# A change to a kernel

A Trainium2 kernel in raw Bass. Each change is traced through the code before it is run; then its result is given, and at the end why.

## The inputs

From the reference program:

~~~python
D_MODEL = 1024
BATCH = 1
SEQ = 256
DEPTH = 1
HEAD_DIM = 128
N_HEADS_MOBA = 8
N_HEADS_GDN = 8
MOBA_WIDTH = N_HEADS_MOBA * HEAD_DIM
GDN_WIDTH = N_HEADS_GDN * HEAD_DIM
MOBA_BLOCK = 256
MOBA_TOPK = 3
MOBA_Q_CHUNK = 32
GDN_CHUNK = 64
CONV_WIDTH = 4
ROPE_THETA = 10000.0
D_FF = -(-8 * D_MODEL // (3 * 256)) * 256
PLE_DIM = 256
EPS = 1e-6
IN_SIZES = (MOBA_WIDTH, MOBA_WIDTH, MOBA_WIDTH, 3 * GDN_WIDTH, GDN_WIDTH,
            N_HEADS_GDN, N_HEADS_GDN, D_MODEL, D_MODEL)
IN_SPLITS = tuple(int(s) for s in np.cumsum(IN_SIZES)[:-1])
IN_WIDTH = int(sum(IN_SIZES))
MEM_LEN = 256
DA_HEADS = 4
DA_QK_DIM = 64
DA_V_DIM = 2 * DA_QK_DIM
DA_WIDTH = DA_HEADS * DA_V_DIM
QK_WIDTH = DA_HEADS * 2 * DA_QK_DIM
POOL_WINDOWS = (2, 4, 8, 16)
POOL_GROUPS = len(POOL_WINDOWS)
POOL_WIDTH = D_MODEL - DA_WIDTH
POOL_GROUP_DIM = POOL_WIDTH // POOL_GROUPS
MIX_WIDTH = DA_WIDTH + POOL_WIDTH
IN_WIDTH_2 = 2 * QK_WIDTH + DA_WIDTH + POOL_WIDTH
ROPE_THETA_2 = 500000.0
def setup_inputs(seed=0):
    out = dict(first_inputs(seed))
    for name, value in second_inputs(seed + 1).items():
        if name != "x":
            out[name + "_2"] = value
    return out
def setup_inputs(seed=0):
    import zlib
    import numpy as np
    out = dict(_drawn_inputs(seed))
    spreads = {}
    factors = {'g_mix_pre_2': 4.329,
     'lambda_q1_2': 8.0,
     'lambda_k1_2': 4.389,
     'lambda_q2_2': 3.741,
     'lambda_k2_2': 2.784,
     'g_subln_2': 8.0,
     'g_mix_post_2': 5.521,
     'g_x_pre_2': 6.352,
     'g_mem_2': 4.304,
     'g_x_post_2': 19.439,
     'g_ffn_pre_2': 12.866,
     'g_ffn_post_2': 31.523}
    for name, (base, spread) in spreads.items():
        noise = np.random.default_rng([zlib.crc32(name.encode()), seed]).standard_normal(out[name].shape)
        drawn = base * np.exp(spread * noise) if base else spread * noise
        out[name] = __import__('jax').numpy.asarray(drawn.astype(out[name].dtype))
    for name, factor in factors.items():
        out[name] = (out[name] * factor).astype(out[name].dtype)
    return out
~~~

## The kernel

This version passes the check below. Parts that the changes do not touch are left out, as marked.

~~~python
from contextlib import ExitStack
import numpy as np
import concourse.bass as bass
from concourse import mybir
F32 = mybir.dt.float32
F32R = mybir.dt.float32r
I32 = mybir.dt.int32
ALU = mybir.AluOpType
ACT = mybir.ActivationFunctionType
AX = mybir.AxisListType
P = 128
SEQ = 256
NT = SEQ // P
D = 1024
KD = D // P
HD = 128
# ... lines 17 to 19 left out
CONV = 4
# ... lines 21 to 28 left out
UNIT = 1024
# ... lines 30 to 68 left out
    def mark(self, *name):
        self.n += 1
        if name:
            self.names[name] = self.n
        return self.sem, 1
# ... lines 74 to 139 left out
    for step in SCHEDULE:
        if step in EMBEDDED:
# ... lines 142 to 147 left out
def build(nc, a, out, known):
# ... lines 149 to 154 left out
    for n, (step, j, _) in enumerate(UNITS):
# ... lines 156 to 162 left out
    SLOT, BEFORE = [], []
# ... lines 164 to 175 left out
    with ctx:
# ... lines 177 to 189 left out
        uH = place("uH", [P, KD, SEQ], F32R)
# ... lines 191 to 203 left out
        x0 = big("x0", 0, [P, NT, D])
# ... lines 205 to 219 left out
        xn0 = big("xn0", 60, [P, NT, D])
# ... lines 221 to 231 left out
        S = big("S", 72, [P, GH, HD])
# ... lines 233 to 300 left out
        rstd0 = tiny(2)
# ... lines 302 to 306 left out
        gain0 = cw[:, CONV * 24:]
# ... lines 308 to 334 left out
        Q = [ctx.enter_context(nc.psum_tensor(f"Q{n}", [P, 512], F32)) for n in range(4)]
        diff_banks = [[Q[0], Q[1], Q[2]], [Q[3], L[0], L[2]]]
        tensor_done, scalar_done, vector_done = sem("tensor_done"), sem("scalar_done"), sem("vector_done")
        w_landed = [sem(f"w_landed{n}") for n in range(RAW)]
        w_hi_there, w_lo_there, w_used = sem("w_hi_there"), sem("w_lo_there"), sem("w_used")
        PE = Done(tensor_done, known.get("pe"))
        AC = Done(scalar_done, known.get("act"))
        VE = Done(vector_done, known.get("dve"))
# ... lines 343 to 347 left out
        def fed(step, units=None):
# ... lines 349 to 363 left out
        def _(sp):
            for t in range(NT):
                sp.dma_start(x0[:, t, :], a["x"][0][t * P:(t + 1) * P, :]).then_inc(landed[f"x{t}"], 16)
# ... lines 367 to 377 left out
            for n in range(2 * NT):
                t, c = n // 2, n % 2
                cc = slice(c * 512, (c + 1) * 512)
                sp.wait_ge(*VE("out", n))
                sp.dma_start(out[0, t * P:(t + 1) * P, cc], h[:, t, cc]).then_inc(stored, 16)
            sp.wait_ge(stored, 2 * NT * 16)
        @block.gpsimd
        def _(pool):
            for n in range(len(UNITS)):
                pool.wait_ge(w_hi_there, n + 1)
                for half in range(2):
                    cc = slice(half * UNIT // 2, (half + 1) * UNIT // 2)
                    hi, lo = halves[SLOT[n]]
# ... lines 391 to 393 left out
        def _(pe):
# ... lines 395 to 399 left out
            def unit(n, k):
                hi, lo = halves[SLOT[n]]
# ... lines 402 to 471 left out
            def skewed_rows(step):
# ... lines 473 to 506 left out
                row_tail(step, uH, uL, KD, HEAD, 0)
                wait_low(source, 1, 1)
                row_tail(step, uH, uL, KD, KD - TAIL, 1, following(step))
# ... lines 510 to 536 left out
            inside = {("moba", 0, 0): ([L[2], L[3]], [VE(("conv", 0, 1), "taps done")]),
# ... lines 538 to 548 left out
                      ("proj_a",): (L, [AC(("gb", 1)), VE(("att", 1), "lo", 1)])}
# ... lines 550 to 560 left out
            def turn_tiles(step, src, tiles, ready):
                for j in tiles:
# ... lines 563 to 567 left out
                    last.then_inc(*PE.mark(step, "turned", j))
            def turn_half(source, t, half):
# ... lines 570 to 581 left out
                last.then_inc(*PE.mark(source, "turned", t, half))
            def wait_low(source, t, half):
                pe.wait_ge(*VE(source, "lo", t, half))
            def turn_embedding():
                pe.wait_ge(landed["p"], 16)
                pe.wait_ge(*VE(("mem",), "lo", 3))
# ... lines 588 to 590 left out
                last.then_inc(*PE.mark(("p",), "turned"))
            def embed():
                pe.wait_ge(*VE(("p",), "lo"))
# ... lines 594 to 602 left out
            def heads2(part):
                for pair in range(2):
# ... lines 605 to 610 left out
                    last.then_inc(*PE.mark(("heads2",), "turned", b))
# ... lines 612 to 628 left out
            def turn_probs(j, bank):
# ... lines 630 to 632 left out
                last.then_inc(*PE.mark(("probs",), "probs turned", j))
# ... lines 634 to 636 left out
            def cross_turn(t):
                for half in range(2):
# ... lines 639 to 643 left out
                    last.then_inc(*PE.mark(("cross",), "turned", t, half))
# ... lines 645 to 657 left out
            def cross_probs(t):
                step = ("cross",)
                for j in range(2):
# ... lines 661 to 665 left out
                    last.then_inc(*PE.mark(step, "probs turned", t, j))
# ... lines 667 to 678 left out
            def conv(gr, part, inside_=None):
# ... lines 680 to 686 left out
                if late:
                    for k in range(KD):
# ... lines 689 to 691 left out
                        for ct in (0, 2):
                            for half in (uH, uL):
                                mm(conv_bank(gr, part, ct), wH[:, k % 2, ct * P:(ct + 1) * P], half[:, k, :], start=k == 0 and half is uH, stop=False)
                    for k in range(KD):
# ... lines 696 to 698 left out
                        for ct in (0, 2):
                            mm(conv_bank(gr, part, ct), wL[:, k % 2, ct * P:(ct + 1) * P], uH[:, k, :], start=False, stop=k == KD - 1)
                for pair in range(1 if late else 0, 2):
                    for k in range(KD):
# ... lines 703 to 707 left out
                        for ct in (pair, pair + 2):
                            bank = conv_bank(gr, part, ct)
                            sH, sL = wH[:, k % 2, ct * P:(ct + 1) * P], wL[:, k % 2, ct * P:(ct + 1) * P]
                            mm(bank, sH, uH[:, k, :], start=k == 0, stop=False)
                            mm(bank, sH, uL[:, k, :], start=False, stop=False)
                            last = mm(bank, sL, uH[:, k, :], start=False, stop=k == KD - 1)
                        if pair == 1 and k % 2 == 1:
                            last.then_inc(w_used, 1)
            def warm(count):
                for i in range(count):
                    mm(Q[i % 2][:, 0:P], C[:, 0, 0:P], C[:, 0, P:SEQ], start=True, stop=True)
            def first_conv():
                step = ("conv", 0, 0)
# ... lines 721 to 729 stand in the diff
                    for k in (2 * j, 2 * j + 1):
                        for ct in range(4):
                            mm(conv_bank(0, 0, ct), wH[:, k % 2, ct * P:(ct + 1) * P], uL[:, k, :], start=False, stop=False)
                for j in range(4):
                    wH, wL = unit(n0 + j, 2)
                    pe.wait_ge(w_lo_there, n0 + j + 1)
                    for k in (2 * j, 2 * j + 1):
                        for ct in range(4):
                            last = mm(conv_bank(0, 0, ct), wL[:, k % 2, ct * P:(ct + 1) * P], uH[:, k, :], start=False, stop=k == KD - 1)
                    last.then_inc(w_used, 1)
            def last_outputs(gr):
                step = ("scan", gr)
                pe.wait_ge(*VE(step, "vn"))
                for i in range(GH):
# ... lines 744 to 746 left out
            for step in SCHEDULE:
                kind = step[0]
                if kind == "u":
                    n = CONV * 24 + KD
                    pe.wait_ge(*VE(step, "constant"))
                    warm(15)
                    pe.wait_ge(landed["ident"], 16)
                    pe.wait_ge(landed["cwr"], 16)
                    pe.wait_ge(landed["ln0"], 16)
                    turn(L[3][:, 0:n], cwr[0:n, :], ident[0:n, 0:n]).then_inc(*PE.mark(step, "taps"))
# ... lines 757 to 763 stand in the diff
                                last.then_inc(*PE.mark(step, "turned", j))
                elif step in INSIDE:
                    continue
                elif kind == "ba":
                    pe.wait_ge(*VE(("u",), "split"))
                    for k in range(KD):
                        mm(Q[0][0:16, 0:SEQ], baH[:, k, :], uH[:, k, :], start=k == 0, stop=False)
                        mm(Q[0][0:16, 0:SEQ], baH[:, k, :], uL[:, k, :], start=False, stop=False)
                        last = mm(Q[0][0:16, 0:SEQ], baL[:, k, :], uH[:, k, :], start=False, stop=k == KD - 1)
                    last.then_inc(*PE.mark(step))
                elif kind == "rates":
                    pe.wait_ge(*VE(("ba",), "turned"))
# ... lines 776 to 783 left out
                elif kind == "tok":
                    gr = step[1]
                    for part in range(3):
                        for t in range(NT):
# ... lines 788 to 797 left out
                            last.then_inc(*PE.mark(step, "turned", part, t))
# ... lines 799 to 814 left out
                elif kind == "feat":
# ... lines 816 to 821 left out
                    for b, (what, t) in enumerate(lots):
# ... lines 823 to 829 left out
                        last.then_inc(*PE.mark(step, "turned", b))
# ... lines 831 to 839 left out
                elif kind == "att":
                    gr = step[1]
                    for b in range(4):
# ... lines 843 to 848 left out
                        last.then_inc(*PE.mark(step, "turned", b))
# ... lines 850 to 860 left out
                    for b, j in enumerate((0, 1, 2)):
# ... lines 862 to 866 left out
                        last.then_inc(*PE.mark(step, "probs turned", b))
# ... lines 868 to 879 left out
                elif kind == "inv":
                    gr = step[1]
                    fill(step, 0)
                    diagonal = [slice(0, HALF), slice(HALF, P)]
# ... lines 884 to 891 left out
                    pe.wait_ge(*VE(("att", gr), "lo", 1))
# ... lines 893 to 895 left out
                    for l in range(1, LEVELS):
# ... lines 897 to 907 left out
                        if l > 1:
                            for t in range(NT):
                                turn_blocks(A[2 + t], T, t).then_inc(*PE.mark(step, "turned", l, t))
# ... lines 911 to 968 left out
                elif kind == "ffn":
# ... lines 970 to 979 left out
                    if c > 0:
                        prev = ("ffn", blk, c - 1)
                        pe.wait_ge(*VE(prev, "hidden", 1))
                        for j in range(2):
# ... lines 984 to 987 left out
                            last.then_inc(*PE.mark(prev, "turned", j))
                    for j in range(half, 2 * half):
                        column_unit(step, j, [L[1], L[3]] if c < 5 else [Q[1], Q[0]], n)
                elif kind == "down":
# ... lines 992 to 995 left out
                    for k in range(KF - TAIL):
                        if k == 1:
# ... lines 998 to 1001 left out
                            last.then_inc(*PE.mark(prev, "turned", 0))
                        elif k == 3 and blk == 1:
                            pe.wait_ge(*VE(prev, "lo", 0))
# ... lines 1005 to 1010 left out
                    pe.wait_ge(*VE(prev, "lo", 0))
                    for t in range(NT):
                        row_tail(step, hH, hL, KF, KF - TAIL, t, following(step) if t else None)
                elif kind == "in2":
# ... lines 1015 to 1017 left out
                    elif c == 3:
# ... lines 1019 to 1023 left out
                        turn(Q[3][:, 0:4], psr[:, :], ident[0:4, 0:4]).then_inc(*PE.mark(("pool",), "scale"))
                        heads2(0)
                    elif c == 2:
                        pe.wait_ge(*AC(("in2", 1), 1))
                        pe.wait_ge(*VE(("in2", 1), "rope", 1))
                        for j in range(4):
                            if j == 2:
                                pe.wait_ge(*VE(("pool",), "scale"))
# ... lines 1032 to 1042 left out
                elif kind == "diff":
                    pe.wait_ge(*AC(("heads2",), "heads", 3))
                    banks = diff_banks
                    for i in range(GH):
                        for m in range(2):
                            d = slice(64 * m, 64 * m + 64)
# ... lines 1049 to 1052 left out
                    for i in range(GH):
                        for m in range(2):
                            d = slice(64 * m, 64 * m + 64)
# ... lines 1056 to 1067 left out
                elif kind == "probs":
                    pe.wait_ge(*VE(("pool",), "lo", 3))
# ... lines 1070 to 1077 left out
                elif kind == "dnorm":
                    for j in range(4):
                        column_unit(("xkv", 2), j, [Q[0], Q[3]], sH=mH, sL=mL)
                    for t in range(NT):
# ... lines 1082 to 1084 left out
                        last.then_inc(*PE.mark(step, "turned", t))
                    pe.wait_ge(*AC(("xkv", 1), 1))
                    for j in range(KD - TAIL):
                        row_unit(("out2",), j, uH, uL, KD)
                elif kind == "out2":
                    for t in range(NT):
                        pe.wait_ge(*VE(("dnorm",), "lo", t))
                        row_tail(step, uH, uL, KD, KD - TAIL, t, following(step) if t else None)
# ... lines 1093 to 1104 left out
        def _(act):
            made = [0]
            copy, actf = nc.scalar.copy, nc.scalar.activation
            def split_up_to(n):
                while made[0] < min(n, len(UNITS)):
                    u = made[0]
                    act.wait_ge(w_landed[u % RAW], 16 * (u // RAW + 1))
                    if BEFORE[u] >= 0:
                        act.wait_ge(w_used, BEFORE[u] + 1)
                    opened = ENTRY.get(u)
                    if opened == SCAN:
                        act.wait_ge(*PE(("scan", 1), "o", 1))
                        act.wait_ge(*VE(("scan", 1), "sum", 1))
                    elif opened == GATE:
                        act.wait_ge(*VE(("e",), "e", 3))
                    elif opened == OUT:
                        act.wait_ge(*VE(("dnorm",), "da", 2 * GH - 1))
                    copy(halves[SLOT[u]][0], raw[:, u % RAW, :]).then_inc(w_hi_there, 1)
                    made[0] += 1
            def hi_wide(step, dst, tiles=range(4)):
                for j in tiles:
                    act.wait_ge(*PE(step, "turned", j))
                    copy(dst[:, 2 * j:2 * j + 2, :], Q[j][:].rearrange("p (k n) -> p k n", k=2)).then_inc(*AC.mark(step, "hi", j))
            def hi_half(step, t, half):
                act.wait_ge(*PE(step, "turned", t, half))
                copy(uH[:, 4 * half:4 * half + 4, t * P:(t + 1) * P], Q[2 * t + half][:].rearrange("p (k n) -> p k n", k=4)).then_inc(*AC.mark(step, "hi", t, half))
            def split_past(step, j):
                split_up_to(NUMBER[step, j] + 1 + SPLIT)
            def split_freed(step, j):
                split_up_to(FREED[NUMBER[step, j]])
# ... lines 1135 to 1144 left out
            def heads2(part):
                dst = dkT if part else dqT
                for pair in range(2):
                    b = 2 * part + pair
                    act.wait_ge(*PE(("heads2",), "turned", b))
                    actf(dst[:, 2 * pair:2 * pair + 2, :], Q[b][:].rearrange("p (h d) -> p h d", h=2), ACT.Copy,
                         scale=1.0 if part else 0.125).then_inc(*AC.mark(("heads2",), "heads", b))
            def cross_heads(t):
                act.wait_ge(*PE(("cross",), "turned", t, 1))
                actf(cqT[:, 4:8, t * P:(t + 1) * P], Q[1][:].rearrange("p (k n) -> p k n", k=4), ACT.Copy, scale=1.0 / 16).then_inc(*AC.mark(("cross",), "heads", t))
# ... lines 1155 to 1160 left out
            def cross_probs(t):
                for j in range(2):
                    act.wait_ge(*PE(("cross",), "probs turned", t, j))
                    copy(cpT[:, j, :, t * P:(t + 1) * P], Q[2 * t + j][:].rearrange("p (h d) -> p h d", h=GH)).then_inc(*AC.mark(("cross",), "probs", t, j))
            def cross_hi(t):
                for c in range(2):
                    act.wait_ge(*PE(("cross",), "out", t, c))
                    copy(uH[:, 4 * c:4 * c + 4, t * P:(t + 1) * P], Q[2 * t + c][:].rearrange("p (h d) -> p h d", h=4)).then_inc(*AC.mark(("cross",), "hi", t, c))
# ... lines 1169 to 1174 left out
            def row_sum(what, b):
# ... lines 1176 to 1178 left out
                cc = slice(c * 512, (c + 1) * 512)
                if what == "ple":
                    actf(L[b][:], L[b][:], ACT.Sigmoid).then_inc(*AC.mark(("norm", what), "gate", t, c))
                else:
                    actf(hg[:, t, cc], L[b][:], ACT.Square, scale=D ** -0.5, accum_out=ss[:, b:b + 1]).then_inc(*AC.mark(("norm", what), "ss", b))
# ... lines 1184 to 1214 left out
            def fill(step, i):
                split_up_to(FIRST[FILLING[step][0]] + i + SPLIT)
# ... lines 1217 to 1220 left out
            for step in SCHEDULE:
# ... lines 1222 to 1224 left out
                if kind in ("ba", "rates", "tri", "conv", "decay", "moba", "tok", "feat", "within", "att", "inv", "scan", "z", "ga", "gb"):
                    split_up_to(consumed + SPLIT - 1)
                if kind == "u":
                    act.wait_ge(*VE(step, "warm"))
                    actf(rt, rt, ACT.Square).then_inc(*AC.mark(step, "warm"))
                    for t in range(NT):
                        act.wait_ge(landed[f"x{t}"], 16)
                        actf(xn0[:, t, :], x0[:, t, :], ACT.Square, accum_out=ss[:, t:t + 1]).then_inc(*AC.mark(step, "ss", t))
                    load("table", table[:, P:], a["table"][:, P:])
                    act.wait_ge(*VE(step, "root", 0))
                    for half in range(2):
                        cc = slice(half * 512, (half + 1) * 512)
                        actf(xn0[:, 0, cc], x0[:, 0, cc], ACT.Copy, scale=rstd0[:, 0:1]).then_inc(*AC.mark(step, "scaled", 0, half))
                    split_up_to(1)
                    act.wait_ge(*VE(step, "root", 1))
                    actf(xn0[:, 1, 512:D], x0[:, 1, 512:D], ACT.Copy, scale=rstd0[:, 1:2]).then_inc(*AC.mark(step, "scaled", 1, 1))
                    for j in (1, 3):
# ... lines 1242 to 1249 stand in the diff
                    act.wait_ge(*VE(step, "ba"))
                    bav = ba.rearrange("p (t n) -> p t n", t=NT)
                    actf(beta.rearrange("p (t n) -> p t n", t=NT), bav[:, :, 0:8], ACT.Sigmoid).then_inc(*AC.mark(step, "beta"))
                    act.wait_ge(landed["alog"], 16)
                    actf(alog, alog, ACT.Exp).then_inc(*AC.mark(step, "alog"))
                    act.wait_ge(*VE(step, "abs"))
                    actf(Q[2][:, 0:16], Q[2][:, 0:16], ACT.Exp, scale=-1.0).then_inc(*AC.mark(step, "exp"))
                    act.wait_ge(*VE(step, "1+exp"))
                    actf(tB, Q[2][:, 0:16], ACT.Ln).then_inc(*AC.mark(step, "ln"))
                elif kind == "conv":
                    if step[2] > 0:
                        silu(step[1], step[2] - 1)
# ... lines 1262 to 1274 left out
                elif kind == "tok":
                    def token_major(part, t):
                        act.wait_ge(*PE(step, "turned", part, t))
# ... lines 1278 to 1310 left out
                elif kind == "feat":
# ... lines 1312 to 1314 left out
                    for b in range(7):
                        if b == 3:
                            fill(step, 1)
                        act.wait_ge(*PE(step, "turned", b))
# ... lines 1319 to 1321 left out
                elif kind == "att":
                    gr = step[1]
                    outs = [qTa[:, 0:2, :], qTa[:, 2:4, :], kTa[:, 0:2, :], kTa[:, 2:4, :]]
                    for b in range(4):
                        act.wait_ge(*PE(step, "turned", b))
                        actf(outs[b], Q[b][:].rearrange("p (h d) -> p h d", h=2), ACT.Copy,
                             scale=float(HD) ** -0.5 if b < 2 else 1.0).then_inc(*AC.mark(step, "heads", b))
# ... lines 1329 to 1340 left out
                    for b in range(3):
                        act.wait_ge(*PE(step, "probs turned", b))
                        copy(prT[:, :, b * P:(b + 1) * P], Q[b][:].rearrange("p (h d) -> p h d", h=GH)).then_inc(*AC.mark(step, "probs", b))
                    for b in range(2):
                        act.wait_ge(*PE(step, "out", b))
                        copy(yH[:, gr * GH + 2 * b:gr * GH + 2 * b + 2, :], Q[3 if b == 0 else 0][:].rearrange("p (h d) -> p h d", h=2)).then_inc(*AC.mark(step, "hi", b))
# ... lines 1347 to 1355 left out
                elif kind == "inv":
# ... lines 1357 to 1362 left out
                    for l in range(1, LEVELS):
                        fill(step, l)
                        if l > 1:
                            for t in range(NT):
                                act.wait_ge(*PE(step, "turned", l, t))
# ... lines 1368 to 1370 left out
                                else:
                                    for d in (slice(0, HALF), slice(HALF, P)):
# ... lines 1373 to 1414 left out
                elif kind == "down":
                    prev = ("ffn", step[1], 5)
                    if step[1] == 1:
# ... lines 1418 to 1420 left out
                        for j in range(4):
                            act.wait_ge(*PE(("mem",), "turned", j))
                            for i in range(2):
                                k = 2 * j + i
                                last = actf(mH[:, k, :], Q[j][:, i * SEQ:(i + 1) * SEQ], ACT.Copy, scale=lnm[:, k:k + 1])
                            last.then_inc(*AC.mark(("mem",), "hi", j))
                        split_past(step, 5)
                        act.wait_ge(*PE(("p",), "turned"))
                        copy(pH[:], Q[3][:].rearrange("p (k n) -> p k n", k=2)).then_inc(*AC.mark(("p",), "hi"))
                        split_past(step, 8)
                        act.wait_ge(*fed(("ple",)))
                        for b in range(4):
                            actf(xv[:, b // 2, b % 2 * 512:(b % 2 + 1) * 512], Q[b][:], ACT.Square, scale=D ** -0.5,
# ... lines 1434 to 1478 left out
                elif kind == "ffn":
# ... lines 1480 to 1488 left out
                    for t in range(NT):
                        gate = Q[t] if c == 1 else L[2 * t]
                        actf(sil[:, t, 0:n], gate[:, 0:n], ACT.Silu, scale=rstd_h[:, t:t + 1]).then_inc(*AC.mark(step, "silu", t))
# ... lines 1492 to 1495 left out
                    for c_ in todo:
# ... lines 1497 to 1503 left out
                        elif (blk, c) == (1, 3):
                            for t in range(NT):
                                act.wait_ge(*VE(("mem",), "rstd", t))
                                actf(mem[:, t, :], mem[:, t, :], ACT.Copy, scale=rstd_m[:, t:t + 1]).then_inc(*AC.mark(("mem",), "scaled", t))
                        for j in range(2 if c_ < 5 else 1):
                            act.wait_ge(*PE(prev, "turned", j))
                            bank = Q[2 * ((c_ + 1) % 2) + j]
                            copy(hH[:, 4 * c_ + 2 * j:4 * c_ + 2 * j + 2, :], bank[:].rearrange("p (k n) -> p k n", k=2)).then_inc(*AC.mark(prev, "hi", j))
                    split_up_to(FREED[consumed - 1] - 1)
                elif kind == "in2":
                    c = step[1]
                    def projected(t):
# ... lines 1516 to 1522 left out
                        actf(dst, src, ACT.Copy, scale=rstd_h[:, t:t + 1]).then_inc(*AC.mark(step, t))
                    if c == 0:
                        split_past(step, 1)
                        for t in range(NT):
                            act.wait_ge(*VE(("next", "ple"), "rstd", t))
                            cc = slice(t * ROPE2, (t + 1) * ROPE2)
                            actf(csr[:, cc], cs[:, cc], ACT.Copy, scale=rstd_h[:, t:t + 1])
                            actf(snr[:, cc], sn[:, cc], ACT.Copy, scale=rstd_h[:, t:t + 1])
# ... lines 1531 to 1555 left out
                elif kind == "diff":
# ... lines 1557 to 1567 left out
                    actf(floor, rs[:, 0:8], ACT.Square, scale=EPS ** 0.5).then_inc(*AC.mark(("dnorm",), "floor"))
                    act.wait_ge(landed["gsub"], 16)
                    actf(gsub[:], gsub[:], ACT.Copy, scale=1.0 - LAM_INIT).then_inc(*AC.mark(("dnorm",), "weights"))
                elif kind == "xkv":
                    c = step[1]
                    if c == 1:
                        for b in range(3):
                            act.wait_ge(*PE(("probs",), "probs turned", b))
# ... lines 1576 to 1579 left out
                elif kind == "pool":
                    act.wait_ge(*VE(step, "scale"))
                    for b in range(2):
                        act.wait_ge(*PE(step, "out", b))
                        for i in range(2):
                            gi = 2 * b + i
                            actf(uH[:, 4 + gi, :], Q[1 + b][:, i * SEQ:(i + 1) * SEQ], ACT.Copy, scale=psc[:, gi:gi + 1]).then_inc(*AC.mark(step, "hi", gi))
# ... lines 1587 to 1591 left out
                elif kind == "dnorm":
                    split_past(("xkv", 2), 3)
                    for t in range(NT):
                        act.wait_ge(*PE(step, "turned", t))
                        copy(uH[:, 0:4, t * P:(t + 1) * P], Q[1 + t][:].rearrange("p (k n) -> p k n", k=4)).then_inc(*AC.mark(step, "hi", t))
                    values_out(2, [Q[0], Q[3]])
                    split_freed(("out2",), KD - TAIL - 1)
                elif kind == "xq":
                    split_freed(step, KD - TAIL - 1)
                    def queries(t, c):
                        act.wait_ge(*(PE(step, "bank", 2 * t + c) if 2 * t + c < 3 else fed(step)))
                        actf(cq[:, t, c * 512:(c + 1) * 512], L[2 * t + c][:], ACT.Copy, scale=rstd_h[:, t:t + 1]).then_inc(*AC.mark(step, t, c))
# ... lines 1604 to 1630 left out
        def _(dve):
# ... lines 1632 to 1635 left out
            def vector_next(ins, *name):
                ins.then_inc(*VE.mark(*name))
                dve.wait_ge(vector_done, VE.n - 1)
# ... lines 1639 to 1642 left out
            def ts(out_, x_, s1, s2_, op0, op1, *name):
                if op1 is None:
                    v(V.tensor_scalar(out_, x_, s1, None, op0), *name)
                else:
                    v(V.tensor_scalar(out_, x_, s1, s2_, op0, op1), *name)
            def stt(out_, x_, s_, y_, op0, op1, *name):
                v(V.scalar_tensor_tensor(out=out_, in0=x_, scalar=s_, in1=y_, op0=op0, op1=op1), *name)
            def rsqrt(dst, src, *name, bank=None):
# ... lines 1651 to 1653 left out
                ts(y.bitcast(I32), src.bitcast(I32), -0.5, 1597463007.0, ALU.mult, ALU.add)
# ... lines 1655 to 1658 left out
            def rsqrt_one(dst, src, *name):
                y, t_, u_ = dst, rt[:, 0:1], rt[:, 1:2]
                ts(y.bitcast(I32), src.bitcast(I32), -0.5, ROOT_MAGIC, ALU.mult, ALU.add)
                ts(t_, y, src, y, ALU.mult, ALU.mult)
                ts(u_, t_, ROOT_CUBIC[0], t_, ALU.subtract, ALU.mult)
                ts(y, u_, ROOT_CUBIC[1], y, ALU.add, ALU.mult)
                ts(t_, y, src, y, ALU.mult, ALU.mult)
                ts(y, t_, ROOT_LAST, y, ALU.subtract, ALU.mult, *name)
            s2P, rqP, kbrP, qerP = Q[3][:, 64:80], Q[3][:, 80:96], Q[3][:, 96:104], Q[3][:, 104:108]
            def lo_half(step, t, half):
                dve.wait_ge(*AC(step, "hi", t, half))
                vector_next(V.tensor_tensor(uL[:, 4 * half:4 * half + 4, t * P:(t + 1) * P], heads(Q[2 * t + half]),
                                            uH[:, 4 * half:4 * half + 4, t * P:(t + 1) * P].bitcast(F32), ALU.subtract), step, "lo", t, half)
            def lo_wide(step, dH, dL, tiles=range(4)):
                for j in tiles:
                    dve.wait_ge(*AC(step, "hi", j))
                    tt(dL[:, 2 * j:2 * j + 2, :], Q[j][:].rearrange("p (k n) -> p k n", k=2), dH[:, 2 * j:2 * j + 2, :].bitcast(F32),
                       ALU.subtract, step, "lo", j)
            def heads(bank, n=GH):
                return bank[:].rearrange("p (h d) -> p h d", h=n)
            def mixed_probs(t):
                dve.wait_ge(*AC(("probs",), "exp", 1, t, 3))
                v(V.reciprocal(ri[:, t * GH:(t + 1) * GH], rs[:, 8 + t * GH:8 + (t + 1) * GH]))
                for i in range(GH):
                    n_ = t * GH + i
                    ts(ri[:, n_:n_ + 1], ri[:, n_:n_ + 1], rs[:, n_:n_ + 1], lam[:, 2:3], ALU.mult, ALU.mult)
                for i in range(GH):
# ... lines 1686 to 1690 left out
                    vector_next(V.scalar_tensor_tensor(out=p_, in0=q_, scalar=ri[:, n_:n_ + 1], in1=p_, op0=ALU.mult, op1=ALU.add),
# ... lines 1692 to 1696 left out
            def root(what, t):
                if RES[what][0]:
                    dve.wait_ge(*AC(("norm", what), "ss", 2 * t + 1))
                    ts(rv[:, t:t + 1], ss[:, 2 * t:2 * t + 1], ss[:, 2 * t + 1:2 * t + 2], EPS, ALU.add, ALU.add)
                    rsqrt_one(rstd_o[:, t:t + 1], rv[:, t:t + 1])
            def added(what, t, half):
                post, pre = RES[what]
                step = ("norm", what)
                b, cc = 2 * t + half, slice(half * 512, (half + 1) * 512)
                name = {"ffn1": (step, "next", t, half), "ffn2": ("out", b)}.get(what, ())
                to = L[b][:] if pre else h[:, t, cc]
                if post:
                    v(V.scalar_tensor_tensor(out=to, in0=L[b][:], scalar=rstd_o[:, t:t + 1], in1=h[:, t, cc],
                                             op0=ALU.mult, op1=ALU.add), *name)
                else:
                    dve.wait_ge(*AC(step, "gate", t, half))
                    v(V.tensor_tensor(L[b][:], L[b][:], e[:, t, cc], ALU.mult))
                    v(V.tensor_tensor(to, L[b][:], h[:, t, cc], ALU.add), *name)
            def scaled(what, t, half):
                if RES[what][1]:
                    b, cc = 2 * t + half, slice(half * 512, (half + 1) * 512)
                    v(V.tensor_tensor(hg[:, t, cc], L[b][:], gB[:, cc], ALU.mult), ("norm", what), "next", t, half)
            def row_root(what, t):
                if RES[what][1]:
                    dve.wait_ge(*AC(("next", what), "hss", t))
                    ts(rv[:, t:t + 1], ss[:, 4 + t:5 + t], 1.0 / D, EPS, ALU.mult, ALU.add)
                    rsqrt_one(rstd_h[:, t:t + 1], rv[:, t:t + 1], ("next", what), "rstd", t)
            def roped(step, t):
                _, gr, part = step
                if t == 0:
                    dve.wait_ge(*fed(step))
                    if gr == 1 and part == 0:
                        dve.wait_ge(*PE(("att", 0), "turned", 3))
# ... lines 1730 to 1739 left out
                tt(to.rearrange("p (h d) -> p h d", h=GH), src, z[:, t, gr * 512:(gr + 1) * 512].rearrange("p (h d) -> p h d", h=GH),
                   ALU.mult, ("yb",), "y", t, gr)
            for step in SCHEDULE:
                kind = step[0]
                if kind == "u":
                    v(V.memset(rt, 1.0), step, "warm")
                    v(V.memset(C[:, 0, :], 1.0), step, "constant")
                    for t in range(NT):
                        dve.wait_ge(*AC(step, "ss", t))
                        ts(rv[:, t:t + 1], ss[:, t:t + 1], 1.0 / D, EPS, ALU.mult, ALU.add)
                        rsqrt_one(rstd0[:, t:t + 1], rv[:, t:t + 1], step, "root", t)
# ... lines 1751 to 1766 stand in the diff
                    dve.wait_ge(landed["ba"], 16)
                    bv = ba_raw.rearrange("p (k n) -> p k n", k=KD)
                    v(V.tensor_copy(baH[:], bv))
                    tt(baL[:], bv, baH[:].bitcast(F32), ALU.subtract, step, "split")
                elif kind == "ba":
                    dve.wait_ge(*PE(step))
                    v(V.tensor_copy(baT[0:16, :], Q[0][0:16, 0:SEQ]), step, "turned")
                elif kind == "rates":
                    dve.wait_ge(*PE(step))
                    v(V.tensor_copy(ba, Q[1][:, 0:32]), step, "ba")
                    a_, b_ = Q[1][:, 32:48], Q[2][:, 0:16]
                    av = a_.rearrange("p (t n) -> p t n", t=NT)
                    dve.wait_ge(landed["dtb"], 16)
                    tt(av, Q[1][:, 0:32].rearrange("p (t n) -> p t n", t=NT)[:, :, 8:16], each(dtb, NT), ALU.add)
                    ts(tB, a_, -1.0, None, ALU.mult, None)
                    tt(b_, a_, tB, ALU.max, step, "abs")
                    dve.wait_ge(*AC(step, "exp"))
                    ts(b_, b_, 1.0, None, ALU.add, None, step, "1+exp")
                    ts(a_, a_, 0.0, None, ALU.max, None)
                    dve.wait_ge(*AC(step, "ln"))
                    tt(a_, a_, tB, ALU.add)
                    ts(a_, a_, -1.0, None, ALU.mult, None)
                    tt(g.rearrange("p (t n) -> p t n", t=NT), av, each(alog, NT), ALU.mult, step, "g")
                elif kind == "conv":
# ... lines 1791 to 1794 left out
                    for ct in range(4):
# ... lines 1796 to 1799 left out
                        ts(dst, src, cwv[:, 3, tile:tile + 1], None, ALU.mult, None)
# ... lines 1801 to 1804 left out
                elif kind == "tok":
# ... lines 1806 to 1810 left out
                    ts(s2, s2P, EPS, None, ALU.add, None)
# ... lines 1812 to 1814 left out
                    ts(rqv[:, :, 0, :], rqv[:, :, 0, :], float(HD) ** -0.5, None, ALU.mult, None)
# ... lines 1816 to 1835 left out
                elif kind == "decay":
# ... lines 1837 to 1839 left out
                    for t in range(NT):
                        dve.wait_ge(*PE(step, "rows", t))
                        if t == 0:
                            tt(edec, heads(Q[0])[:, :, P - 1], gcv[:, 0, :], ALU.subtract, step, "glast")
                        tt(heads(Q[t]), heads(Q[t]), over(gcv[:, t, :], P), ALU.subtract)
                        tt(Dm[:, t], heads(Q[t]), each(neg_kq, GH), ALU.add, step, "decay log", t)
                elif kind == "feat":
# ... lines 1847 to 1849 left out
                    for t in range(NT):
                        vector_next(V.tensor_tensor(kb[:, t], tok[:, t, 1], over(kbrP[:, t * GH:(t + 1) * GH], HD), ALU.mult), step, "kb", t)
                    for t in range(NT):
                        vector_next(V.tensor_tensor(tok[:, t, 1], tok[:, t, 1], over(rqv[:, t, 1, :], HD), ALU.mult), step, "kn", t)
                        if t == 0:
                            vector_next(V.tensor_tensor(qe[:], tok[:, 1, 0], over(qerP, HD), ALU.mult), step, "qe", 1)
                        vector_next(V.tensor_tensor(tok[:, t, 0], tok[:, t, 0], over(rqv[:, t, 0, :], HD), ALU.mult), step, "qn", t)
                elif kind == "within":
# ... lines 1858 to 1860 left out
                    for t in range(NT):
                        dve.wait_ge(*AC(("decay", gr), "decay", t))
                        for pair in range(2):
                            dve.wait_ge(*PE(("feat", gr), "kk", t, pair))
                            kk_ = Q[2 * t + pair][:].rearrange("p (i a d) -> p i a d", i=2, a=2)
                            hs = slice(2 * pair, 2 * pair + 2)
                            vector_next(V.tensor_tensor(AT[:, t, hs], kk_[:, :, 0, :], Dm[:, t, hs], ALU.mult))
                            vector_next(V.tensor_tensor(aT[:, t, hs], kk_[:, :, 1, :], Dm[:, t, hs], ALU.mult), ("feat", gr), "attn", t, pair)
# ... lines 1869 to 1873 left out
                elif kind == "att":
# ... lines 1875 to 1883 left out
                    for part, (t, h0, h1) in enumerate(((0, 0, GH), (1, 0, 2), (1, 2, GH))):
                        dve.wait_ge(*AC(step, "exp", t, h1 - 1))
                        cc = slice(P, 3 * P) if t else slice(0, P)
                        share = Q[3][:, t * GH + h0:t * GH + h1]
                        v(V.reciprocal(share, rs[:, t * GH + h0:t * GH + h1]))
                        tt(pr[:, h0:h1, cc], pr[:, h0:h1, cc], over(share, cc.stop - cc.start), ALU.mult, step, "probs", part)
                    for d in (slice(0, HALF), slice(HALF, P)):
                        v(V.tensor_tensor(Td[d].rearrange("p t h d -> p (t h) d"), AT[d, :, :, d].rearrange("p t h d -> p (t h) d"),
                                          each(folded(1)[d], NT * GH), ALU.mult))
                    tt(Td[:].rearrange("p t h d -> p (t h) d"), each(folded(0), NT * GH), Td[:].rearrange("p t h d -> p (t h) d"),
                       ALU.subtract, ("inv", gr), "Td")
                    for b in range(2):
                        dve.wait_ge(*AC(step, "hi", b))
                        k0 = gr * GH + 2 * b
                        tt(yL[:, k0:k0 + 2, :], heads(Q[3 if b == 0 else 0], 2), yH[:, k0:k0 + 2, :].bitcast(F32), ALU.subtract, step, "lo", b)
                elif kind == "inv":
# ... lines 1900 to 1902 left out
                    lower, upper = slice(0, HALF), slice(HALF, P)
                    dve.wait_ge(*PE(("att", gr), "out", 1))
                    v(V.memset(TT[upper, :, :, lower], 0.0))
                    for l in range(1, LEVELS):
# ... lines 1907 to 1913 left out
                        for t in range(NT):
                            dve.wait_ge(*PE(step, "Y", l, t))
                            if l < LEVELS - 1:
                                tt(T[:, t], T[:, t], blocks(A[t]), ALU.subtract, step, "T", l, t)
                            else:
                                ts(TT[lower, t, :, upper], blocks(A[t])[lower], -1.0, None, ALU.mult, None, step, "TT", l, t)
                elif kind == "scan":
# ... lines 1921 to 1924 left out
                    tt(vn[:, 1], vn[:, 1], heads(Q[2]), ALU.subtract, step, "vn")
                    for t in range(NT):
# ... lines 1927 to 1933 left out
                        ts(rv[:, 0:GH], soP, 1.0 / HD, EPS, ALU.mult, ALU.add)
                        rsqrt(r1[:, t * GH:(t + 1) * GH], rv[:, 0:GH], bank=Q[3])
                        gated(t, gr, heads(Q[t]))
                elif kind == "proj_a":
                    dve.wait_ge(*AC(("ga", 1)))
                    for t in range(NT):
                        for c in range(2):
# ... lines 1941 to 1943 left out
                            vector_next(V.tensor_tensor(gt, gt, L[2 * t + c][:], ALU.mult), step, "mul", 2 * t + c)
# ... lines 1945 to 1965 left out
                elif kind == "norm":
# ... lines 1967 to 1977 left out
                    scaled(what, 0, 0)
# ... lines 1979 to 2012 left out
                elif kind == "ffn":
                    _, blk, c = step
                    n = 512 if c < 5 else 256
                    def low(c_, j):
                        prev = ("ffn", blk, c_)
                        dve.wait_ge(*AC(prev, "hi", j))
# ... lines 2019 to 2035 left out
                elif kind == "down":
                    if step[1] == 1:
                        dve.wait_ge(landed["lnm"], 16)
                        for j in range(4):
                            dve.wait_ge(*AC(("mem",), "hi", j))
# ... lines 2041 to 2044 left out
                        dve.wait_ge(*AC(("p",), "hi"))
                        tt(pL[:], heads(Q[3], 2), pH[:].bitcast(F32), ALU.subtract, ("p",), "lo")
                        dve.wait_ge(landed["lnp"], 16)
                        for t in range(NT):
# ... lines 2049 to 2051 left out
                            for c in range(2):
                                cc = slice(c * 512, (c + 1) * 512)
# ... lines 2054 to 2074 left out
                elif kind == "in2":
# ... lines 2076 to 2091 left out
                    if c == 1:
                        dve.wait_ge(*PE(("pool",), "scale"))
# ... lines 2094 to 2107 left out
                elif kind == "pool":
                    for t in range(NT):
                        mixed_probs(t)
                    for gi in range(4):
                        dve.wait_ge(*AC(step, "hi", gi | 1))
# ... lines 2113 to 2119 left out
                elif kind == "dnorm":
# ... lines 2121 to 2128 left out
                    for t in range(NT):
                        dve.wait_ge(*AC(step, "hi", t))
                        vector_next(V.tensor_tensor(uL[:, 0:4, t * P:(t + 1) * P], heads(Q[1 + t]), uH[:, 0:4, t * P:(t + 1) * P].bitcast(F32),
                                                    ALU.subtract), step, "lo", t)
                elif kind == "cross":
                    def copy_heads(t):
                        dve.wait_ge(*PE(step, "turned", t, 0))
# ... lines 2136 to 2154 left out
                    for t in range(NT):
                        for c in range(2):
                            dve.wait_ge(*AC(step, "hi", t, c))
# ... lines 2158 to 2179 left out
~~~

## The check

Each version is built for the chip and then run in the instruction-level simulator with its race detector on. The run must end, and the outputs must be finite and agree with the reference within bounds. A version can fail by a data race, a semaphore race, a deadlock, NaN or inf, wrong values, a read of memory that it has not written, or a refusal by the build. The simulator fills memory that was never written with NaN and refuses most reads of bytes that still belong to an earlier tile. The race detector takes semaphore waits and drains, with what follows from them, as order. Queue order serves between TensorE's matmuls and transposes, except in the row-tile case below; on another engine it does not order a compute instruction's write after an earlier compute instruction's read, whatever the distance. It also counts as data races, when nothing orders them, two engines on one PSUM bank and 32-partition quadrant, reads included; two matmuls from different row tiles of one tiling mode into one bank and quadrant; and two Pool instructions in which different Q7 cores both read or both write the same 16 partitions, the cores being counted from each operand's start partition. A wait on an engine's compute instruction covers its earlier compute instructions. Most reads of SBUF or PSUM bytes last written under another tensor's name are refused, padding included.

## Change 1, to the kernel above

~~~diff
--- before.py
+++ after.py
@@ -721,9 +721,9 @@
                 n0 = FIRST[step]
                 for j in range(4):
                     wH, wL = unit(n0 + j, 2)
-                    pe.wait_ge(*(AC(("u",), "hi", j) if j % 2 else VE(("u",), "hi", j)))
                     pe.wait_ge(w_hi_there, n0 + j + 1)
                     for k in (2 * j, 2 * j + 1):
+                        pe.wait_ge(*(AC(("u",), "hi", j) if k % 2 else VE(("u",), "hi", j)))
                         for ct in range(4):
                             mm(conv_bank(0, 0, ct), wH[:, k % 2, ct * P:(ct + 1) * P], uH[:, k, :], start=k == 0, stop=False)
                     pe.wait_ge(*VE(("u",), "lo", j))
@@ -757,7 +757,7 @@
                     warm(5)
                     for t in range(NT):
                         for j in range(4):
-                            pe.wait_ge(*(VE(step, "scaled", t, j // 2) if (t, j // 2) == (1, 0) else AC(step, "scaled", t, j // 2)))
+                            pe.wait_ge(*(VE(step, "scaled", 1, j) if t == 1 and j < 2 else AC(step, "scaled", t, j // 2)))
                             for i in range(2):
                                 last = turn(Q[j][:, i * SEQ + t * P:i * SEQ + (t + 1) * P], xn0[:, t, (2 * j + i) * P:(2 * j + i + 1) * P], ident)
                             if t == 1:
@@ -1238,13 +1238,12 @@
                     split_up_to(1)
                     act.wait_ge(*VE(step, "root", 1))
                     actf(xn0[:, 1, 512:D], x0[:, 1, 512:D], ACT.Copy, scale=rstd0[:, 1:2]).then_inc(*AC.mark(step, "scaled", 1, 1))
-                    for j in (1, 3):
+                    for j in range(4):
+                        k = 2 * j + 1
                         act.wait_ge(*PE(step, "turned", j))
-                        for i in range(2):
-                            k = 2 * j + i
-                            last = actf(uH[:, k, :], Q[j][:, i * SEQ:(i + 1) * SEQ], ACT.Copy, scale=gain0[:, k:k + 1])
-                        last.then_inc(*AC.mark(step, "hi", j))
-                        split_up_to(j + 2 if j == 1 else 4)
+                        actf(uH[:, k, :], Q[j][:, SEQ:2 * SEQ], ACT.Copy, scale=gain0[:, k:k + 1]).then_inc(*AC.mark(step, "hi", j))
+                        if j < 3:
+                            split_up_to(j + 2)
                 elif kind == "rates":
                     split_up_to(consumed + SPLIT + 1)
                     act.wait_ge(*VE(step, "ba"))
@@ -1751,16 +1750,15 @@
                         if t == 0:
                             dve.wait_ge(*PE(step, "taps"))
                             v(V.tensor_copy(cw, L[3][:, 0:CONV * 24 + KD]), step, "taps")
-                    ts(xn0[:, 1, 0:512], x0[:, 1, 0:512], rstd0[:, 1:2], None, ALU.mult, None, step, "scaled", 1, 0)
+                    for j in range(2):
+                        cc = slice(j * SEQ, (j + 1) * SEQ)
+                        vector_next(V.tensor_scalar(xn0[:, 1, cc], x0[:, 1, cc], rstd0[:, 1:2], None, ALU.mult), step, "scaled", 1, j)
                     for j in range(4):
-                        if j % 2:
-                            dve.wait_ge(*AC(step, "hi", j))
-                        else:
-                            dve.wait_ge(*PE(step, "turned", j))
-                            for i in range(2):
-                                k = 2 * j + i
-                                ts(uH[:, k, :], Q[j][:, i * SEQ:(i + 1) * SEQ], gain0[:, k:k + 1], None, ALU.mult, None, *((step, "hi", j) if i else ()))
+                        dve.wait_ge(*PE(step, "turned", j))
+                        ts(uH[:, 2 * j, :], Q[j][:, 0:SEQ], gain0[:, 2 * j:2 * j + 1], None, ALU.mult, None, step, "hi", j)
                         for i in range(2):
+                            if i == 1:
+                                dve.wait_ge(*AC(step, "hi", j))
                             k = 2 * j + i
                             stt(uL[:, k, :], Q[j][:, i * SEQ:(i + 1) * SEQ], gain0[:, k:k + 1], uH[:, k, :].bitcast(F32),
                                 ALU.mult, ALU.subtract, *((step, "lo", j) if i else ()))
~~~

### Trace

1. The diff, hunk by hunk.
 - PE, `first_conv`: one wait per j on `hi` becomes one wait per k, VE for even k and AC for odd k. It concerns `uH[:, k, :]` and semaphores `vector_done`, `scalar_done`.
 - PE, step "u": for t = 1, j = 0 and 1 now wait on `VE(step, "scaled", 1, j)`; j = 2, 3 keep the AC wait. It concerns `xn0[:, 1, :]` and the transposes into `Q[j]`.
 - ACT, step "u": it now evacuates the odd half `Q[j][:, SEQ:2*SEQ]` of all four banks into `uH[:, 2j+1, :]`; the `split_up_to` calls become 2, 3, 4 after j = 0, 1, 2.
 - DVE, step "u": the scaling of `xn0[:, 1, 0:512]` becomes two pieces of 256 columns.
 - DVE, step "u": it now evacuates the even half `Q[j][:, 0:SEQ]` of all four banks into `uH[:, 2j, :]`, then computes `uL` for both halves, waiting on AC before the second.

2. The scaled pieces. DVE writes `xn0[:, 1, 0:256]` as ("scaled", 1, 0) and `xn0[:, 1, 256:512]` as ("scaled", 1, 1). The PE transposes for j read columns `(2*j + i) * P` onward: j = 0 reads 0:256, j = 1 reads 256:512, j = 2 and 3 read 512:1024. The last range comes from ACT's `actf(xn0[:, 1, 512:D], ...)`, marked ("scaled", 1, 1) on AC. The VE and AC names live in separate `Done` objects, so the shared name does not collide. For t = 0 the expression falls to `AC(step, "scaled", 0, j // 2)`, as before. Each tile therefore meets the wait for its own bytes.

3. The operands of the new scaling. `V.tensor_scalar(xn0[:, 1, cc], x0[:, 1, cc], rstd0[:, 1:2], None, ALU.mult)` has the same positional form as the helper's `V.tensor_scalar(out_, x_, s1, None, op0)`, all in SBUF. `vector_next` increments and then waits for `VE.n - 1`, meaning every DVE instruction up to the one before this. For j = 0 that predecessor is the tap copy or an earlier root instruction, already issued, so it completes. The scalar `rstd0[:, 1:2]` was made by `rsqrt_one(..., "root", 1)`; whether `v` waits for it is in omitted lines, but the old `ts` on the same scalar went through the same `v`. With the visible code, a tap copy issued only at t = 0 precedes root 1, so the last instruction before the first piece is root 1, and that is the helper `v`'s own wait to cover. That is not settled by a printed line, and nothing is rested on it.

4. Deadlock in the splitting. After j = 0 ACT calls `split_up_to(2)`, after j = 1 `split_up_to(3)`, after j = 2 `split_up_to(4)`; the old order was 3 after j = 1 and 4 after j = 3. Could unit 3 now wait on something that needs ACT's `hi` 3? Its waits are `w_landed` and, if `BEFORE[u] >= 0`, `w_used`. PE raises `w_used` in `first_conv` only in the last loop, after the first loop has already required `w_hi_there` to reach n0 + 4. In the old code that would also have been a cycle, so within these four units no such wait can be unsatisfied. The `w_landed` wait belongs to DMA. No cycle is visible.

5. `first_conv` waits. j = 0: k = 0 waits VE hi 0, k = 1 waits AC hi 0. j = 3: k = 6 waits VE hi 3, k = 7 waits AC hi 3. Writers: DVE `ts(uH[:, 2 * j, :], ...)` marks VE hi j for k = 2j, and ACT marks AC hi j for k = 2j + 1. Every name that PE waits for is marked, and each covers the plane it reads. The `uL` pass still waits `VE(("u",), "lo", j)`, marked at i = 1, after i = 0.

6. `uL` operands. For i = 0 `stt` reads `uH[:, 2j, :]`, which DVE itself wrote one instruction earlier. For i = 1 it reads `uH[:, 2j+1, :]` after `dve.wait_ge(*AC(step, "hi", j))`. The bytes are written in time. Values are unchanged, since `gain0[:, k:k+1]` and the bank half match k in both engines.

7. The bank question. Each `Q[n]` is `psum_tensor([P, 512], F32)`: 512 × 4 = 2048 bytes per partition, a whole 2 KiB bank, over all four quadrants. SEQ is 256, so the two halves of `Q[j]` are columns 0:256 and 256:512 of the same bank. Who reads them, and when?
 - ACT: `act.wait_ge(*PE(step, "turned", j))`, then `actf(uH[:, k, :], Q[j][:, SEQ:2 * SEQ], ...)`.
 - DVE: `dve.wait_ge(*PE(step, "turned", j))`, then `ts(uH[:, 2 * j, :], Q[j][:, 0:SEQ], ...)`, then `stt` at i = 0, also on `Q[j][:, 0:SEQ]`.

 Both are released by the same PE mark. The Trainium skill's PSUM page says that ScalarE and VectorE on one bank and quadrant collide even when both only read, and at disjoint columns too.

8. Is there an ordering line between the two? Trip j = 0: ACT's previous waits are VE root 1 and PE turned 0. VE root 1 precedes DVE's scaling, so it says nothing about DVE's reads of Q[0]. DVE's first wait on AC hi 0 stands inside `if i == 1`, after the `ts` and after the i = 0 `stt`. So neither DVE read is ordered after ACT's read. In the other direction ACT waits on no VE mark in its loop. Q[0] is thus read by two engines with nothing between them.

9. Trip j = 1: DVE has passed AC hi 0 but not AC hi 1; ACT may be in `Q[1][:, 256:512]` while DVE reads `Q[1][:, 0:256]`. Trip j = 3 is the same with Q[3]. In the removed code the odd j were read by ACT, with DVE held by `if j % 2: dve.wait_ge(*AC(step, "hi", j))` before touching the bank, and the even j were read by DVE alone. That hand-over per bank is what is gone. Only the i = 1 `stt` remains ordered after ACT's read.

10. Could scheduling hide it? The detector takes waits and drains as order, not timing, so the `split_up_to` copies that delay ACT between trips provide none. The fault holds on every schedule, for all four banks, at the start of the run.

11. Weighing. The space is unchanged, the names all match, and no cycle or missing write was found. The one fault is the ACT and DVE reads of the same bank Q[j] with no order, first met at Q[0]. The forecast is a data race in the PSUM bank sense, before any value could be compared.

Verdict before the run: it fails with a data race (chance of passing: 3 in 100).

### Result

The version failed with a data race.

~~~text
PsumBankConflict: PSUM bank conflict (core 0): Activation READ(Q0) and the earlier DVE READ(Q0) both use PSUM bank 4, partitions 0-31, and nothing orders them: the earlier instruction is DVE instruction #20 and engine Activation is only synchronized with DVE instructions through #18.
Prior Instruction I-9284 : DVE TensorScalarPtr wait:S[tensor_done]>=2 out=[dt.float32r@uH_52_set:[[2048, 128], [1, 256]]] in=[dt.float32@Q0_set:[[512, 128], [1, 256]], dt.float32@small_55_set+146:[[960, 128], [1, 1]]] op0=AluOpType.mult reverse0=False op1=AluOpType.bypass reverse1=False apply_transpose=False is_tensor_scalar_addr=False is_scalar_tensor_tensor=False is_tensor_tensor_scan=False negate_second_output=False  update:S[vector_done]++1
Current Instruction I-7625 : ACT Activation wait:S[tensor_done]>=2 out=[dt.float32r@uH_52_set+256:[[2048, 128], [1, 256]]] in=[dt.float32@Q0_set+256:[[512, 128], [1, 256]], 0, dt.float32@small_55_set+147:[[960, 128], [1, 1]], 0] func=ActivationFunctionType.Copy  update:S[scalar_done]++1
~~~

## Trying a fix

Steps 7 and 8 found this fault. PSUM bank 4 is Q0. DVE #20 is the `ts` on `Q[0][:, 0:SEQ]`; ACT's `actf` on columns 256 on knows DVE only through #18. DVE must wait for AC hi j before its first read of `Q[j]`.

~~~diff
--- before.py
+++ after.py
@@ -1755,9 +1755,7 @@
                         vector_next(V.tensor_scalar(xn0[:, 1, cc], x0[:, 1, cc], rstd0[:, 1:2], None, ALU.mult), step, "scaled", 1, j)
                     for j in range(4):
-                        dve.wait_ge(*PE(step, "turned", j))
+                        dve.wait_ge(*AC(step, "hi", j))
                         ts(uH[:, 2 * j, :], Q[j][:, 0:SEQ], gain0[:, 2 * j:2 * j + 1], None, ALU.mult, None, step, "hi", j)
                         for i in range(2):
-                            if i == 1:
-                                dve.wait_ge(*AC(step, "hi", j))
                             k = 2 * j + i
                             stt(uL[:, k, :], Q[j][:, i * SEQ:(i + 1) * SEQ], gain0[:, k:k + 1], uH[:, k, :].bitcast(F32),
~~~

ACT reads each `Q[j]` after PE turned j, and DVE's `ts` and both `stt` now follow ACT's mark, so all four banks are handed over and the PE writes stay covered. ACT's loop waits on no DVE mark of this loop, so no cycle appears, and values are unchanged. The remaining risk is a second fault behind the first: the split scaling, or the left-out banks of `first_conv` and unit waits. It weighs little. Chance of passing: 92 in 100.

The patched version passed the check.

The run confirms that waiting on `AC(step, "hi", j)` removes the bank conflict in all four trips; it was not run on a chip. The patch is a cure. "DVE must wait for AC hi j before its first read" is too strong: ACT could instead wait for a VE mark put on the i = 0 `stt`. The patch gives up the early even plane: `hi` of DVE now follows ACT's, so the AC wait for odd k in `first_conv` holds nothing back.

## Why change 1 failed

The deciding rule is in the check's description: two engines on one PSUM bank and 32-partition quadrant need an order, reads included. The Trainium skill's PSUM page says the same of the chip. Before the change, one engine wrote both `uH` planes of each bank, and DVE entered the odd banks only after ACT's `hi` mark.

That page measures such overlapping reads on trn2 as `PSUM_COLLISION` with mostly wrong data, so on a chip the results can be wrong when the reads overlap; not run here.

The trace in hindsight. The forecast before the first run was right, and steps 7 and 8 decided it.

Step 4 holds against the printed `first_conv`: the `uH` and `uL` passes come before the loop that raises `w_used`, and the first loop waits for `w_hi_there` up to n0 + 4. Its list of the waits in `split_up_to` leaves out those chosen by `ENTRY.get(u)`, and the contents of `ENTRY` are left out of the listing; the patched version keeps the same `split_up_to` calls and its run ends.

Step 3 left open what the omitted body of `v` waits for and said so. The patched version keeps that scaling and passes, which settles the doubt for the simulator.

To carry over. When a change puts two engines on one PSUM tile, even at disjoint columns, check whether their accesses, reads included, meet in one bank and quadrant, and find the waits or drains that order each such pair, in either direction.
